# Hymba layer: latent attention and S5 state-space branches, GLU, normalised output

A Trainium2 kernel in Tile, and a series of changes to it. Each change is traced through the code, then its result is given.

A first phase walks the 16 token tiles in pairs, normalises and transposes them, and multiplies by split hi/lo weights on the TensorEngine, leaving z, u and gate values in DRAM tiles. Between those blocks, `step` advances generators that build the rope and S5 tables on the VectorEngine within a metered `BUDGET`. The second phase is one loop over `t`: each unit of query block and head goes through `scores`, `expo`, `norm`, `transp` and `av` at the lags `NLAG`, `LAG` and `AVLAG`, while `s5_pre` and `s5_post` advance the S5 group generators at the steps given by `PLACE`. A third phase, `mixer`, applies GELU, the GLU, both gates, the output matmuls and the final normalisation. Tile derives all semaphores from the tiles' reads and writes, so the traced order of writes and reads, and the slot count of each pool tag, are what the kernel itself has to get right.

## The inputs

The reference program's inputs, by name, type and shape:

~~~text
x: float32 [1, 2048, 1024]
positions: int32 [1, 2048]
pre_norm_g: float32 [1, 1024]
w_in: float32 [1, 1024, 1984]
q_norm_g: float32 [1, 256]
w_uq: float32 [1, 256, 768]
kv_norm_g: float32 [1, 128]
w_ukv: float32 [1, 128, 1024]
attn_out_g: float32 [1, 512]
s5_lam_re: float32 [1, 2, 32, 64]
s5_lam_im: float32 [1, 2, 32, 64]
s5_log_dt: float32 [1, 2, 32]
s5_b_re: float32 [1, 2, 32, 64, 16]
s5_b_im: float32 [1, 2, 32, 64, 16]
s5_c_re: float32 [1, 2, 32, 16, 64]
s5_c_im: float32 [1, 2, 32, 16, 64]
s5_d: float32 [1, 512]
w_glu: float32 [1, 512, 512]
b_glu: float32 [1, 512]
ssm_out_g: float32 [1, 512]
w_out: float32 [1, 1024, 1024]
post_norm_g: float32 [1, 1024]
~~~

## The kernel

This version passes the check below. Parts that the changes do not touch are left out, as marked.

~~~python
import math
from contextlib import ExitStack
import numpy as np
import concourse.bass as bass
import concourse.tile as tile
from concourse import mybir
from concourse.masks import make_identity
from concourse._compat import with_exitstack
F32 = mybir.dt.float32
F32R = mybir.dt.float32r
BF16 = mybir.dt.bfloat16
I32 = mybir.dt.int32
AF = mybir.ActivationFunctionType
ALU = mybir.AluOpType
AX = mybir.AxisListType
PSUM = bass.MemoryType.PSUM
DRAM = bass.MemoryType.DRAM
P = 128
SEQ = 2048
DM = 1024
KD = DM // P
NT = SEQ // P
NH = 4
QR = 256
ROPE = 64
HALF = ROPE // 2
NZ = 448
NG = 32
GH = 16
T = 8
NC = SEQ // T
EPS = 1e-6
SCALE = (128 + 64) ** -0.5
MAGIC = 1.5 * 2.0 ** 23
TWO_PI = 2.0 * math.pi
# ... lines 36 to 41 left out
GELU_C = math.sqrt(2.0 / math.pi)
GELU_A = 0.044715
BUDGET = 1800
MANUAL = {mybir.EngineType.PE, mybir.EngineType.Activation, mybir.EngineType.DVE, mybir.EngineType.Pool, mybir.EngineType.SP}
def f32(a):
    return a.bitcast(F32)
class Metered:
    def __init__(self, eng):
        self.eng, self.n = eng, 0
    def __getattr__(self, name):
        f = getattr(self.eng, name)
        def call(out, *a, **k):
            self.n += 60 + math.prod(out.shape[1:])
            return f(out, *a, **k)
        return call
class Scratch:
    def __init__(self, pool, shape, tag):
        self.pool, self.shape, self.tag = pool, list(shape), tag
    def __call__(self):
        n = math.prod(self.shape[1:])
        t = self.pool.tile([P, 32 if n <= 32 else 512], F32, tag=self.tag, name=self.tag)[:, :n]
        return t.rearrange("p (a b) -> p a b", b=self.shape[2]) if len(self.shape) == 3 else t
# ... lines 64 to 95 left out
def exp_of(eng, sc, pool, out, x):
# ... lines 97 to 108 left out
    e = pool.tile(sc.shape, I32, tag="expi", name="expi")
# ... lines 110 to 113 left out
def bc(ap, dims):
    return ap.to_broadcast(dims)
@with_exitstack
def tile_hymba(ctx, tc, x, pos, inv_freq, pre_g, w_in, q_g, w_uqT, w_uqr, kv_g, w_ukT, w_uv, attn_g,
# ... lines 118 to 121 left out
    V, A, G, PE, SP = nc.vector, nc.scalar, nc.gpsimd, nc.tensor, nc.sync
    xv = x.rearrange("(c s) d -> s c d", s=NT)
    ov = out.rearrange("(c s) d -> s c d", s=NT)
    dram = ctx.enter_context(tc.tile_pool(name="dram", bufs=1, space=DRAM))
    con = ctx.enter_context(tc.tile_pool(name="con", bufs=1))
    sm = ctx.enter_context(tc.tile_pool(name="sm", bufs=4))
    u_d = dram.tile([8, NG // 4, 2, 4 * GH, P], F32, tag="u_d", name="u_d")
    g_d = dram.tile([NT, P, 8, P], F32, tag="g_d", name="g_d")
    z_d = dram.tile([NT, P, NZ], F32, tag="z_d", name="z_d")
    o_d = dram.tile([NT, P, NH, P], F32, tag="o_d", name="o_d")
    y_d = dram.tile([8, NG // 4, 2, 4 * GH, P], F32, tag="y_d", name="y_d")
    k_d = dram.tile([NG, GH, 2 * T + 1, GH], F32, tag="k_d", name="k_d")
    ident = con.tile([P, P], F32, tag="ident", name="ident")
    make_identity(nc, ident)
    nhalf = con.tile([P, 4], F32, tag="nhalf", name="nhalf")
    G.memset(nhalf, -0.5)
    kvg = con.tile([P, 1], F32, tag="kvg", name="kvg")
    kvgs = con.tile([P, 1], F32, tag="kvgs", name="kvgs")
    qg = con.tile([P, 2], F32, tag="qg", name="qg")
    qgs = con.tile([P, 2], F32, tag="qgs", name="qgs")
    preg = con.tile([P, KD], F32, tag="preg", name="preg")
    def small_consts():
        SP.dma_start(kvg, kv_g)
        V.tensor_scalar(kvgs, kvg, SCALE, None, ALU.mult)
        SP.dma_start(qg, q_g)
        V.tensor_scalar(qgs, qg, SCALE, None, ALU.mult)
    def rsqrt_of(ss, n, scale, eps=EPS):
        v = sm.tile([P, n], F32, tag=f"rv{n}", name="rv")
        r = sm.tile([P, n], F32, tag=f"rr{n}", name="rr")
        V.tensor_scalar(v, ss, scale, eps, ALU.mult, ALU.add)
        G.tensor_tensor(r, v, nhalf[:, :n], ALU.pow)
        return r
    def split(hi, lo, src, scale=None):
        if scale is None:
            A.activation(hi, src, AF.Copy)
            V.tensor_tensor(lo, src, f32(hi), ALU.subtract)
        else:
            A.activation(hi, src, AF.Copy, scale=scale)
            V.scalar_tensor_tensor(lo, src, scale, f32(hi), ALU.mult, ALU.subtract)
    def mm3(ps, ahi, alo, bhi, blo, first, last):
        PE.matmul(ps, ahi, bhi, start=first, stop=False)
        PE.matmul(ps, ahi, blo, start=False, stop=False)
        PE.matmul(ps, alo, bhi, start=False, stop=last)
    midp = ctx.enter_context(tc.tile_pool(name="mid", bufs=1, side="right"))
    ropec = midp.tile([P, NT, HALF], F32, tag="ropec", name="ropec")
    ropes = midp.tile([P, NT, 2, HALF], F32, tag="ropes", name="ropes")
    F, n_tab = {}, 0
    for nm, m in ([("qr", T), ("qi", T)] + [(f"bt{i}", GH) for i in range(3)] + [("br", GH), ("bi", GH)]
                  + [(f"ct{i}", GH) for i in range(3)] + [(f"aa{i}", 16) for i in range(4)]
                  + [("bc", 16), ("bs", 16), ("rt", 1)]):
        F[nm] = 4 * n_tab, m
        n_tab += m
    tab_d = dram.tile([P, NG // 4, 4 * n_tab], F32, tag="tab_d", name="tab_d")
    ph1, ph1a, ph1b, ph1g = (ExitStack() for _ in range(4))
    def pool(st, name, bufs, **kw):
        return st.enter_context(tc.tile_pool(name=name, bufs=bufs, reuse_waits="tile", **kw))
    wp = {"z": pool(ph1a, "wpa", 1)}
    wp["u"] = wp["z"]
    stg = pool(ph1, "stg", 8, side="right")
    jp = pool(ph1, "jp", 1, side="right")
    hp = pool(ph1, "hp", 1, side="right")
    hh = hp.tile([P, KD, 2, P], F32R, tag="hh", name="hh")
    hl = hp.tile([P, KD, 2, P], F32R, tag="hl", name="hl")
    wp["gs"] = pool(ph1, "wpc", 1, side="right")
    wp["ga"] = pool(ph1g, "wpb", 1, side="right")
    s5t = pool(ph1g, "s5t", 7, side="right")
    xp = pool(ph1b, "xp", 2, side="right")
    s5p = pool(ph1b, "s5p", 1, side="right")
    psT = pool(ph1, "psT", 2, space=PSUM)
    psZ = pool(ph1, "psZ", 5, space=PSUM)
    psK = pool(ph1, "psK", 1, space=PSUM)
    BLK = [("z", 0, NZ), ("u", 960, 512), ("ga", 448, 512), ("gs", 1472, 512)]
    wh, wl = {}, {}
    def load_raw(nm, c0, n, k):
        ring, tag = (stg, "st") if k % 4 == 3 else (s5t, "sc")
        raw = ring.tile([P, 512], F32, tag=tag, name=f"raw_{nm}{k}")
        SP.dma_start(raw[:, :n], w_in[k * P:(k + 1) * P, c0:c0 + n])
        return raw
    def split_w(nm, n, k, raw):
        if nm not in wh:
            wh[nm] = wp[nm].tile([P, KD, n], F32R, tag=f"wh_{nm}", name=f"wh_{nm}")
            wl[nm] = wp[nm].tile([P, KD, n], F32R, tag=f"wl_{nm}", name=f"wl_{nm}")
        split(wh[nm][:, k, :], wl[nm][:, k, :], raw[:, :n], preg[:, k:k + 1])
    def load_w(nm, c0, n, ks=range(KD)):
        for k in ks:
            split_w(nm, n, k, load_raw(nm, c0, n, k))
    def load_x(s):
        xt = xp.tile([P, DM], F32, tag="xt", name=f"xt{s}")
        SP.dma_start(xt, xv[s])
        return xt
    def norm_x(xt):
        junk = jp.tile([P, DM], BF16, tag="junk", name="junk")
        ss = sm.tile([P, 1], F32, tag="ss", name="ss")
        A.activation(junk, xt, AF.Square, accum_out=ss)
        r = rsqrt_of(ss, 1, 1.0 / DM)
        V.tensor_scalar(xt, xt, r, None, ALU.mult)
    def turn(xt, t):
        pts = []
        for j in range(2):
            pt = psT.tile([P, 4, P], F32, tag="pt", name="pt")
            for k in range(4):
                PE.transpose(pt[:, k, :], xt[:, (4 * j + k) * P:(4 * j + k + 1) * P], ident)
            pts.append(pt)
        for j in range(2):
            split(hh[:, 4 * j:4 * j + 4, t, :], hl[:, 4 * j:4 * j + 4, t, :], pts[j])
    def gemm(nm, n, t, between=None):
        ps = psZ.tile([P, 512], F32, tag="z", name=f"z_{nm}")
# ... lines 229 to 233 left out
    def do_z(s, between=None):
        ps = gemm("z", NZ, s % 2, between)
        z = stg.tile([P, 512], F32, tag="st", name="zst")
        A.activation(z[:, :NZ], ps[:, :NZ], AF.Copy)
        junk = jp.tile([P, DM], BF16, tag="junk", name="junk")
        ss = sm.tile([P, 2], F32, tag="ss2", name="ss2")
        A.activation(junk[:, :256], z[:, 0:256], AF.Square, accum_out=ss[:, 0:1])
        A.activation(junk[:, 256:384], z[:, 256:384], AF.Square, accum_out=ss[:, 1:2])
        v = sm.tile([P, 2], F32, tag="rv2", name="rv")
        r = sm.tile([P, 2], F32, tag="rr2", name="rr")
# ... lines 244 to 249 left out
    def gemm_t(nm, half):
        ps = psZ.tile([P, 2, 2, P], F32, tag="z", name=f"z_{nm}")
# ... lines 252 to 257 left out
    def do_u(s, half):
        ps = gemm_t("u", half)
        st = stg.tile([P, 2, 2, P], F32, tag="st", name="ust")
# ... lines 261 to 265 left out
    def do_gate(s, nm, half, k):
        ps = gemm_t(nm, half)
        t = stg.tile([P, 2, 2, P], F32, tag="tt", name="tt", bufs=2)
        A.activation(t, ps, AF.Tanh, scale=0.5)
        st = stg.tile([P, 2, 2, P], F32, tag="st", name="gst")
# ... lines 271 to 273 left out
    VM = Metered(V)
    def rope_tables():
        pi = s5p.tile([P, NT], I32, tag="pi", name="pi")
        pf = s5p.tile([P, NT], F32, tag="pf", name="pf")
        SP.dma_start(pi, pos)
        V.tensor_copy(pf, pi)
        inv = s5p.tile([P, HALF], F32, tag="inv", name="inv")
        SP.dma_start(inv, bc(inv_freq, [P, HALF]))
        sc = Scratch(s5t, [P, NT, HALF], "sc")
        ang, r = sc(), sc()
        d = [P, NT, HALF]
        VM.tensor_tensor(ang, bc(pf.unsqueeze(2), d), bc(inv.unsqueeze(1), d), ALU.mult)
        yield from reduce_angle(VM, sc, r, ang)
        yield from sincos(VM, sc, ropes[:, :, 1, :], ropec, r)
        VM.tensor_scalar(ropes[:, :, 0, :], ropes[:, :, 1, :], -1.0, None, ALU.mult)
    def s5_params():
        e = VM
        sc = Scratch(s5t, [P, NG], "scs")
        def new(tag, m=1):
            return s5p.tile([P, NG] + ([m] if m > 1 else []), F32, tag=tag, name=tag)
        def store(nm, ap):
            o, m = F[nm]
            G.dma_start(tab_d[:, :, o:o + 4 * m], ap.rearrange("p (q g) m -> p q (g m)", g=4))
        def neg(src, m):
            t_ = Scratch(s5t, [P, NG, m], "sc")()
            e.tensor_scalar(t_, src, -1.0, None, ALU.mult)
            return t_
# ... lines 301 to 376 left out
        idx = {nm: s5p.tile([P, 16], F32, tag="idx" + nm, name="idx") for nm in "ab"}
# ... lines 378 to 382 left out
        for nm, src in (("b", ph2), ("a", ph32)):
# ... lines 384 to 406 left out
            if nm == "b":
                store("bs", so)
                store("bc", co)
            else:
                store("aa3", so)
                store("aa2", co)
                store("aa1", neg(so, 16))
                store("aa0", neg(co, 16))
            yield
        br, bi = new("br", GH), new("bi", GH)
        d = [P, NG, GH]
        def cm(orr, oi, ar, ai, xr_, xi_):
            ar, ai = bc(ar.unsqueeze(2), d), bc(ai.unsqueeze(2), d)
            t1 = sg()
            e.tensor_tensor(orr, xr_, ar, ALU.mult)
            yield
            e.tensor_tensor(t1, xi_, ai, ALU.mult)
            yield
            e.tensor_tensor(orr, orr, t1, ALU.subtract)
            yield
            e.tensor_tensor(oi, xr_, ai, ALU.mult)
# ... lines 428 to 434 left out
        SP.dma_start(rawi, b_im)
        yield from wait_steps(2)
        yield from cm(br, bi, fr, fi, rawr, rawi)
        store("br", br)
        store("bi", bi)
        yield
        x1, x2 = sg(), sg()
        yield from cm(x1, x2, ep_r, ep_i, br, bi)
        store("bt1", x1)
        store("bt2", x2)
# ... lines 445 to 448 left out
        store("bt0", neg(x2, GH))
        yield from wait_steps(2)
        pc = psK.tile([P, 4, P], F32, tag="k", name="pc")
        rawn = neg(rawi, GH)
        yield from wait_steps(1)
        for n in range(4):
            w = slice(8 * n, 8 * n + 8)
            for j, (l_, r_) in enumerate(((br, rawr), (bi, rawn))):
                PE.matmul(pc[:, n, :], l_[:, w, :].rearrange("p g h -> p (g h)"),
                          r_[:, w, :].rearrange("p g h -> p (g h)"), start=j == 0, stop=j == 1)
        dsk = s5p.tile([P, 4], F32, tag="dsk", name="dsk")
        SP.dma_start(dsk, s5_d)
        yield from wait_steps(2)
        cst = Scratch(s5t, [P, 4, P], "sc")()
        for n in range(4):
            e.scalar_tensor_tensor(cst[:, n, :], ident, dsk[:, n:n + 1], pc[:, n, :], ALU.mult, ALU.add)
        for j in range(8):
            w = slice(GH * j, GH * j + GH)
            SP.dma_start(k_d[j::8, :, T, :].rearrange("n i h -> i n h"), cst[w, :, w])
        yield
        x1, x2 = sg(), sg()
        yield from cm(x1, x2, lbr, lbi, rawr, rawi)
        store("ct0", x1)
        store("ct2", neg(x1, GH))
        store("ct1", neg(x2, GH))
        yield
    def tables():
        yield from rope_tables()
        yield from s5_params()
    gen = tables()
    def wait_steps(n):
        for _ in range(n):
            VM.n += BUDGET
            yield
    def step():
        VM.n -= BUDGET
        while VM.n < 0 and next(gen, "end") != "end":
            pass
    def blocks(s):
        pair = [(do_u, (s, 0)), (do_u, (s, 1)), (do_gate, (s, "ga", 0, 0)), (do_gate, (s, "ga", 1, 2)),
                (do_gate, (s, "gs", 0, 4)), (do_gate, (s, "gs", 1, 6))]
        x1 = xs[1]
        z0, z1 = [(do_z, (s, (lambda: turn(x1, 1)) if s <= 2 else None))], [(do_z, (s + 1,))]
        for f, a in z0 + z1 + pair if s in (0, NT - 2) else z0 + pair + z1:
            f(*a)
            yield
    def absorbed():
        uq = [s5t.tile([P, 512], F32, tag="sc", name=f"uqT{j}") for j in range(2)]
        ukT = s5t.tile([P, 512], F32, tag="sc", name="ukT")
# ... lines 498 to 502 left out
        for k in range(2):
            pw = psZ.tile([P, 512], F32, tag="z", name="pw")
            for h in range(NH):
                o = (h % 2) * 256 + k * P
                PE.matmul(pw[:, h * P:(h + 1) * P], uq[h // 2][:, o:o + P], ukT[:, h * P:(h + 1) * P], start=True, stop=True)
            pws.append(pw)
        yield
        raw = stg.tile([P, 2, 256], F32, tag="st", name="rawq")
        SP.dma_start(raw, w_uqr)
        yield
        for k in range(2):
            split(wab_h[:, k, :], wab_l[:, k, :], pws[k], qg[:, k:k + 1])
            split(wqr_h[:, k, :], wqr_l[:, k, :], raw[:, k, :], qgs[:, k:k + 1])
        yield
    xt = xp.tile([P, DM], F32, tag="xt", name="xt0")
    halves = [slice(0, 512), slice(512, DM)]
    for c in halves:
        SP.dma_start(xt[:, c], xv[0][:, c])
    SP.dma_start(preg, pre_g)
    raws = [load_raw(*BLK[0], k) for k in range(4)]
    xs = [xt, load_x(1)]
    ss = sm.tile([P, 2], F32, tag="ss2", name="ss")
    junk = jp.tile([P, DM], BF16, tag="junk", name="junk")
    for j, c in enumerate(halves):
        A.activation(junk[:, c], xt[:, c], AF.Square, accum_out=ss[:, j:j + 1])
    v, r = (sm.tile([P, 1], F32, tag=f"r{x_}1", name=f"r{x_}") for x_ in "vr")
# ... lines 529 to 532 left out
    for k in range(2):
        split_w("z", NZ, k, raws[k])
    turn(xt, 0)
    for k in range(2, 4):
        split_w("z", NZ, k, raws[k])
    load_w(*BLK[0], range(4, 5))
    norm_x(xs[1])
    load_w(*BLK[0], range(5, KD))
    for s in range(0, NT, 2):
        last = s + 2 == NT
        blk = blocks(s)
        for n in range(4 if last else 8):
            next(blk)
            if s == 0 and n == 0:
                load_w(*BLK[1])
                small_consts()
            if not last and n == 0:
                xs = [load_x(s + 2), load_x(s + 3)]
            if s == 0 and n in (1, 2):
                load_w(*BLK[1 + n])
            if not last and n in ((4, 5) if s == 0 else (1, 2)):
                norm_x(xs[n - (4 if s == 0 else 1)])
            if n == 7 and s == 0:
                turn(xs[0], 0)
            elif n >= 6 and s > 0:
                turn(xs[n - 6], n - 6)
            if s > 0:
                step()
    assert next(gen, "end") == "end"
    ph1b.close()
    ph1a.close()
    ph2, ph2s, ph2q, s5x = (ExitStack() for _ in range(4))
    vp = pool(ph2, "vp", 1)
    kn_h = vp.tile([P, NT, P], F32R, tag="kn_h", name="kn_h")
    kn_l = vp.tile([P, NT, P], F32R, tag="kn_l", name="kn_l")
    wuv = vp.tile([P, 512], F32, tag="wuv", name="wuv")
# ... lines 569 to 572 left out
    kT_h = kp.tile([P, SEQ], F32R, tag="kT_h", name="kT_h")
    kT_l = kp.tile([P, SEQ], F32R, tag="kT_l", name="kT_l")
    krS = kp.tile([P, SEQ], F32R, tag="krS", name="krS")
    def keys(q):
        t4 = slice(4 * q, 4 * q + 4)
        c = slice(q * 512, q * 512 + 512)
        zk = stg.tile([P, 4, P], F32, tag="st", name="zk")
        zr = stg.tile([P, 4, 2, HALF], F32, tag="st", name="zr")
        SP.dma_start(zk, z_d[t4, :, 256:384].rearrange("s c d -> c s d"))
        SP.dma_start(zr.rearrange("p s a b -> p s (a b)"), z_d[t4, :, 384:448].rearrange("s c d -> c s d"))
        yield
        kr2 = stg.tile([P, 4, 2, ROPE], F32, tag="st", name="kr2")
        kab = stg.tile([P, 2, 4, 2, HALF], F32, tag="tt", name="kab", bufs=2)
        V.tensor_tensor(kab[:, 0], zr, bc(ropec[:, t4, :].unsqueeze(2), [P, 4, 2, HALF]), ALU.mult)
        G.tensor_tensor(kab[:, 1], zr[:, :, ::-1, :], ropes[:, t4], ALU.mult)
        d2 = [P, 4, 2, ROPE]
        G.tensor_tensor(kr2, bc(kab[:, 0].rearrange("p s a b -> p s (a b)").unsqueeze(2), d2),
                        bc(kab[:, 1].rearrange("p s a b -> p s (a b)").unsqueeze(2), d2), ALU.add)
        A.activation(kn_h[:, t4, :], zk, AF.Copy)
        yield
        pt = psT.tile([P, 512], F32, tag="pt", name="ptk")
        for i in range(4):
            PE.transpose(pt[:, i * P:(i + 1) * P], zk[:, i, :], ident)
        split(kT_h[:, c], kT_l[:, c], pt)
        V.tensor_tensor(kn_l[:, t4, :], zk, f32(kn_h[:, t4, :]), ALU.subtract)
        yield
        pr = psZ.tile([P, 512], F32, tag="z", name="ptr")
        for i in range(4):
            PE.transpose(pr[:, i * P:(i + 1) * P], kr2[:, i].rearrange("p a b -> p (a b)"), ident)
        A.activation(krS[:, c], pr, AF.Copy)
        V.tensor_tensor(krS[64:P, c], pr[64:P, :], f32(krS[64:P, c]), ALU.subtract)
        yield
    zqs = {}
    def load_zq(b):
        zqs[b] = qt_p.tile([P, 2, QR], F32, tag="zq", name="zq")
        SP.dma_start(zqs[b], z_d[2 * b:2 * b + 2, :, 0:QR].rearrange("s c d -> c s d"))
    def qprep(b, ps_pool, tg):
# ... lines 610 to 614 left out
        pt = ps_pool.tile([P, 512], F32, tag=tg, name="ptq")
# ... lines 616 to 620 left out
        zh = qt_p.tile([P, 2, 256], F32R, tag="zh", name="zh")
        zl = qt_p.tile([P, 2, 256], F32R, tag="zl", name="zl")
# ... lines 623 to 628 left out
        def nope(h):
            qo[h] = qp.tile([P, 4, 256], F32R, tag="qo", name=f"qo{b}_{h}")
            ps = ps_pool.tile([P, 512], F32, tag=tg, name="psq")[:, 0:256]
# ... lines 632 to 638 left out
        def rope(t):
            s = 2 * b + t
            ps = ps_pool.tile([P, 512], F32, tag=tg, name="psr")
# ... lines 642 to 647 left out
            ta = qt_p.tile(d, F32, tag="ta", name="ta")
            tb = qt_p.tile(d, F32, tag="tb", name="tb")
            V.tensor_tensor(ta, pv, bc(ropec[:, s, :].unsqueeze(1).unsqueeze(1), d), ALU.mult)
            V.tensor_tensor(tb, pv[:, :, ::-1, :], bc(ropes[:, s, :, :].unsqueeze(1), d), ALU.mult)
            q2 = qt_p.tile([P, NH, 2, ROPE], F32, tag="qd", name="qd", bufs=2)
# ... lines 653 to 657 left out
        def rope_turn(t):
            pt = ps_pool.tile([P, NH, P], F32, tag=tg, name="ptr2")
# ... lines 660 to 671 left out
    def both(*gens):
# ... lines 673 to 680 left out
        return out
    def run(g, n):
        for _ in range(n):
            next(g)
# ... lines 685 to 695 left out
    run(ks[1], 1)
    run(ks[2], 1)
    ph1g.close()
    qp = pool(ph2s, "qp", 6)
    qt_p = pool(ph2q, "qt", 1)
    wab_h = qt_p.tile([P, 2, 512], F32R, tag="wab_h", name="wab_h")
    wab_l = qt_p.tile([P, 2, 512], F32R, tag="wab_l", name="wab_l")
    wqr_h = qt_p.tile([P, 2, 256], F32R, tag="wqr_h", name="wqr_h")
    wqr_l = qt_p.tile([P, 2, 256], F32R, tag="wqr_l", name="wqr_l")
    run(ab, 1)
    q0 = qprep(0, psZ, "z")
    next(q0)
    run(ks[2], 1)
    next(blk)
    run(ks[1], 2)
    run(ks[3], 1)
    V.tensor_scalar(wuv, wuv, kvg, None, ALU.mult)
    run(ab, 1)
    run(q0, 1)
    run(ks[2], 1)
    run(ks[3], 1)
    run(q0, 1)
    next(blk)
    run(ks[2], 1)
    run(q0, 1)
    run(q0, 1)
    run(ks[3], 1)
    run(q0, 1)
    run(q0, 1)
    run(ks[3], 1)
    run(q0, 1)
    run(q0, 1)
    qo0 = []
    def q0run():
        qo0.append((yield from q0))
    both(q0run())
    ph1.close()
    s1 = pool(s5x, "s1", 1, side="right")
    s2 = pool(s5x, "s2", 1, side="right")
    psP = pool(ph2, "psP", 2, space=PSUM)
    psA = pool(ph2, "psA", 1, space=PSUM)
# ... lines 737 to 740 left out
    Gt = [s1.tile([P, 2 * NC + 2], F32, tag=f"G{i}", name=f"G{i}") for i in range(2)]
    Xm = [s1.tile([P, 2, NC], F32, tag=f"X{i}", name=f"X{i}") for i in range(2)]
    Bm = [s1.tile([P, 4, 2, 32], F32, tag=f"Bm{i}", name=f"Bm{i}") for i in range(2)]
# ... lines 744 to 746 left out
    def s5_load(q):
        tb = s1.tile([P, 4 * n_tab], F32, tag="tab", name=f"tab{q}", bufs=2)
        SP.dma_start(tb, tab_d[:, q, :])
        def fld(nm, n=1):
            o, m = F[nm]
            ap = tb[:, o:o + 4 * m * n]
            return ap.rearrange("p (r g m) -> p g r m", r=n, g=4) if n > 1 else ap.rearrange("p (g m) -> p g m", g=4)
# ... lines 754 to 756 left out
    def u_load(q):
        f = S5[q]
        f["u"] = s1.tile([P, 2, 4, P], F32, tag="u4", name=f"u4_{q}")
# ... lines 760 to 762 left out
    U = [s1.tile([P, 2, 4, P], F32R, tag=f"u{x_}", name=f"u{x_}") for x_ in "hl"]
    M = [s1.tile([P, 4, P], F32R, tag=f"m{x_}", name=f"m{x_}") for x_ in "hl"]
# ... lines 765 to 777 left out
        def q4(q):
            return bc(q.unsqueeze(1).unsqueeze(3), d)
        def c4(c):
            return bc(c.unsqueeze(2), d)
        return tile_.rearrange("p a (s h) -> p a s h", h=GH), q4(q_r), c4(c1), q4(q_i), c4(c2)
    def two(eng, tile_, tmp, *o):
        t4, q1, c1, q2, c2 = ops4(tile_, *o)
        eng.tensor_tensor(t4, q1, c1, ALU.mult)
        eng.tensor_tensor(ops4(tmp, *o)[0], q2, c2, ALU.mult)
    def v_build(q, i):
        f = S5[q]
        vt = s2.tile([P, 2, P], F32, tag="v", name="v", bufs=6)
        tmp = s2.tile([P, 2, P], F32, tag="tmp", name="tmp", bufs=2)
# ... lines 791 to 794 left out
    def b_build(q):
        for p_, c in ((slice(0, 64), slice(0, GH)), (slice(64, P), slice(GH, 32))):
            G.tensor_copy(Bm[q % 2][p_, :, :, c], S5[q]["bb"][p_])
        yield
    def k_build(q):
        f = S5[q]
        bm = Bm[q % 2]
        pk = psM.tile([P, 512], F32, tag="m", name="pk")
# ... lines 803 to 806 left out
        ks = s2.tile([P, P], F32, tag="ks", name="ks")
# ... lines 808 to 813 left out
        m3 = s1.tile([P, 4, P], F32, tag="m3", name="m3")
# ... lines 815 to 818 left out
    def in_time(t):
        return t.rearrange("p r (c a) -> p r a c", a=2)
    def of_tiles(t):
        return t.rearrange("p r (a c) -> p r a c", a=2)
    def group(g):
        q, i = divmod(g, 4)
        f = S5[q]
        uh, ul = (t_[:, :, i] for t_ in U)
        wt = s2.tile([P, 2, P], F32, tag="w", name="w")
        tmp = s2.tile([P, 2, P], F32, tag="tmp", name="tmp", bufs=2)
# ... lines 829 to 834 left out
        t3 = s2.tile([P, 3, 16, 16], F32, tag="t3", name="t3", bufs=2)
        t3b = s2.tile([P, 2, 16, 16], F32, tag="t3b", name="t3b")
        d = [P, 2, 16, 16]
        def b4(t):
            return bc(t[:, i, :].unsqueeze(1).unsqueeze(1), d)
        G.tensor_tensor(t3[:, 0:2], bc(f["aa"][:, i, 1:3, :].unsqueeze(3), d), b4(f["bc"]), ALU.mult)
        G.tensor_tensor(t3b, bc(f["aa"][:, i, 0:2, :].unsqueeze(3), d), b4(f["bs"]), ALU.mult)
        yield "pre"
        yield "post"
        G.tensor_tensor(t3[:, 0:2], t3[:, 0:2], t3b, ALU.add)
        t3 = t3.rearrange("p a b c -> p a (b c)")
        yield "pre"
        pw = psM.tile([P, 512], F32, tag="m", name="pw2")
        for ri in range(2):
            PE.transpose(pw[:, ri * P:(ri + 1) * P], wt[:, ri, :], ident)
        wh_, wl_ = (s2.tile([P, 256], F32R, tag=x_, name=x_) for x_ in ("wTh", "wTl"))
        split(wh_, wl_, pw[:, 0:256])
        yield "post"
        A.activation(t3[:, 2, :], t3[:, 0, :], AF.Copy, scale=-1.0)
        yield "pre"
        yield "post"
        yield "pre"
        px = psM.tile([P, 2, NC], F32, tag="m", name="px")
# ... lines 858 to 863 left out
        ta = s2.tile(d, F32, tag="ta", name="ta")
        tb = s2.tile(d, F32, tag="tb", name="tb")
# ... lines 866 to 882 left out
        hc = s2.tile(d, F32, tag="hc", name="hc")
        tb2 = s2.tile(d, F32, tag="tb2", name="tb2")
# ... lines 885 to 893 left out
        py = psY.tile([P, 2, P], F32, tag="y", name="py")
# ... lines 895 to 901 left out
        if i == 0:
            f["y"] = s1.tile([P, 2, 4, P], F32, tag="y4", name=f"y4_{q}")
        A.activation(f["y"][:, :, i, :], py, AF.Copy)
        if i == 3:
            for s8 in range(8):
                SP.dma_start(y_d[s8, q].rearrange("a (g h) c -> h (a g) c", g=4),
                             f["y"][s8 * GH:(s8 + 1) * GH].rearrange("h a g c -> h (a g) c"))
        yield "end"
    S5_0 = 3
    START = [S5_0]
    for g_ in range(NG):
        START.append(START[-1] + (6 if g_ in (20, 21) else 7))
    PLACE = {t_: (g_, t_ - START[g_]) for g_ in range(NG) for t_ in range(START[g_], START[g_ + 1])}
    V_AT = [0, 1, 3, 4]
    live, extra = [], []
    def s5_pre(t):
        if t == -1:
            s5_load(0)
            u_load(0)
            extra.append(u_split(0, 0))
        if t in V_AT:
            extra.append(v_build(0, V_AT.index(t)))
        if t == 1:
            extra.append(b_build(0))
        if t == V_AT[3] + 2:
            extra.append(k_build(0))
        g, o = PLACE.get(t, (-1, 0))
        if g >= 0:
            q, i = divmod(g, 4)
            if o == 0:
                live.append(group(g))
                if i == 0 and q < 7:
                    s5_load(q + 1)
            if i == 1 and o == 3:
                extra.append(u_split(q, 1))
            if i == 1 and o == (4 if q == 0 else 0):
                extra.append(m_split(q))
            if q > 0 and i == 0 and o == 1:
                extra.append(k_build(q))
            if q < 7:
                if i == 1 and o == 5:
                    u_load(q + 1)
                if o == 5:
                    extra.append(v_build(q + 1, i))
                if i == 2 and o == 4:
                    extra.append(b_build(q + 1))
                if i == 3 and o == 4:
                    extra.append(u_split(q + 1, 0))
        for x_ in list(extra):
            if next(x_, "end") == "end":
                extra.remove(x_)
        for x_ in live:
            next(x_)
    def s5_post(t):
        for x_ in list(live):
            if next(x_) == "end":
                live.remove(x_)
    def scores(qo, st, i):
# ... lines 960 to 962 left out
        ps = psS.tile([P, 512], F32, tag="s", name="sc")
# ... lines 964 to 970 left out
    def expo(st, i):
        qt, kb = i % 2, i // 2
        e = ep.tile([P, 512], F32, tag="e", name="e")
        A.activation(e, st.pop("s"), AF.Exp, bias=st["nm"][:, qt, kb:kb + 1], accum_out=st["L"][:, qt, kb:kb + 1])
        st["e"][qt, kb] = e
    def stats(st):
        nm, L = st["nm"], st["L"]
        d = [P, 2, 4]
        m = sm.tile([P, 2], F32, tag="m", name="m")
        V.tensor_reduce(m, nm, AX.X, ALU.min)
        f = sm.tile(d, F32, tag="f", name="f")
# ... lines 982 to 986 left out
        t = sm.tile([P, 2], F32, tag="lt", name="lt")
# ... lines 988 to 991 left out
    def norm(st, i, eng):
        qt, kb = i % 2, i // 2
        e, f = st["e"][qt, kb], st["f"][:, qt, kb:kb + 1]
        if eng == "V":
            V.tensor_scalar(e, e, f, None, ALU.mult)
        elif eng == "G":
            G.tensor_tensor(e, e, bc(f, [P, 512]), ALU.mult)
        else:
            A.activation(e, e, AF.Copy, scale=f)
    def transp(st, j, tail=None):
        pt = (psX if tail and j % 3 == 2 else psP).tile([P, 2, 2, P], F32, tag="p", name="pt2")
# ... lines 1003 to 1007 left out
        if tail is None:
            hi = pp.tile([P, 512], F32R, tag="phi", name="phi")
            lo = pp.tile([P, 512], F32R, tag="plo", name="plo")
        else:
            hi = pp.tile([P, 512], F32R, tag="phi" if j % 2 else "plo", name="phi")
            lo = ep.tile([P, 512], F32R, tag="e", name="plo")
# ... lines 1014 to 1017 left out
    def av(st, j):
        if j == 0:
            st["av"] = psA.tile([P, 256], F32, tag="av", name="av")
        hi, lo = st["p"].pop(j)
        for kk in range(2):
            kt = 2 * j + kk
            w = slice(kk * 256, (kk + 1) * 256)
            o = st["av"]
            PE.matmul(o, kn_h[:, kt, :], hi[:, w], start=kt == 0, stop=False)
            PE.matmul(o, kn_l[:, kt, :], hi[:, w], start=False, stop=False)
            PE.matmul(o, kn_h[:, kt, :], lo[:, w], start=False, stop=kt == NT - 1)
        if j == 7:
            st["avs"] = op.tile([P, 256], F32, tag="avs", name="avs", bufs=1)
            A.activation(st["avs"], st["av"], AF.Copy)
    def unit_out(b, h, st):
        ps = psQ.tile([P, 512], F32, tag="q", name="po")[:, 0:256]
        PE.matmul(ps, wuv[:, h * P:(h + 1) * P], st["avs"], start=True, stop=True)
        o = op.tile([P, 2, P], F32, tag="o", name="o")
# ... lines 1036 to 1039 left out
    def out_weights():
# ... lines 1041 to 1043 left out
        def load_w3(n):
            raws.append(rawp.tile([P, DM], F32, tag="raw", name="raw"))
            if n < 2:
                SP.dma_start(raws[n].rearrange("p (k c) -> p k c", k=2),
                             w_glu[2 * n * P:2 * (n + 1) * P, :].rearrange("(k p) c -> p k c", p=P))
            elif n < KD + 2:
                SP.dma_start(raws[n], w_out[(n - 2) * P:(n - 1) * P, :])
        load_w3(0)
        load_w3(1)
        ga = wp3.tile([P, KD], F32, tag="ga", name="ga")
        SP.dma_start(ga[:, 0:4], attn_g)
        SP.dma_start(ga[:, 4:8], ssm_g)
        halfc = wp3.tile([P, 1], F32, tag="halfc", name="halfc")
        G.memset(halfc, 0.5)
        hb = wp3.tile([P, 4], F32, tag="hb", name="hb")
        SP.dma_start(hb, b_glu)
        ones = wp3.tile([P, 1], F32, tag="ones", name="ones")
        G.memset(ones, 1.0)
        wg_h = wp3.tile([P, 4, 512], F32R, tag="wg_h", name="wg_h")
        wg_l = wp3.tile([P, 4, 512], F32R, tag="wg_l", name="wg_l")
        W3.update(hb=hb, ones=ones, wg_h=wg_h, wg_l=wg_l)
        for k in range(KD):
            wo_h[k] = wp3.tile([P, DM], F32R, tag=f"woh{k}", name=f"woh{k}")
            wo_l[k] = wp3.tile([P, DM], F32R, tag=f"wol{k}", name=f"wol{k}")
        yield
        yield
        for n in range(KD + 2):
            k = n - 2
            if n < 2:
                hi, lo = (w[:, 2 * n:2 * n + 2, :].rearrange("p k c -> p (k c)") for w in (wg_h, wg_l))
            else:
                hi, lo = wo_h[k], wo_l[k]
            sc = halfc if n < 2 else ga[:, k:k + 1]
            for c in (slice(0, 512), slice(512, DM)):
                A.activation(hi[:, c], raws[n][:, c], AF.Copy, scale=sc)
                G.tensor_tensor(raws[n][:, c], raws[n][:, c], bc(sc, [P, 512]), ALU.mult)
                G.tensor_tensor(lo[:, c], raws[n][:, c], f32(hi[:, c]), ALU.subtract)
                if n == 1 and c.start:
                    for w, f in ((ga[:, 0:4], 0.5), (ga[:, 4:8], 0.125), (hb, 0.5)):
                        V.tensor_scalar(w, w, f, None, ALU.mult)
# ... lines 1084 to 1086 left out
    def mixer():
        hb, ones, wg_h, wg_l = (W3[n] for n in ("hb", "ones", "wg_h", "wg_l"))
        yp = pool(ctx, "yp", 2, side="right")
        tp = pool(ctx, "tp", 2, side="right")
        og = [pool(ctx, "og0", 1, side="right")]
        ps3 = pool(ctx, "ps3", 2, space=PSUM, side="right")
        lp = {}
        def half(ap, h):
            return ap[:, 2 * h:2 * h + 2].rearrange("p a t c -> p (a t c)")
        def load_y(m):
            a, s8 = divmod(2 * m, 8)
            y = yp.tile([P, 4, 2, P], F32, tag="y", name="y")
# ... lines 1099 to 1102 left out
        def load_og(d):
            pl, m = og[d["m"] % 2], d["m"]
            d["o"] = pl.tile([P, 4, 2, P], F32, tag="o", name="o")
            d["g"] = pl.tile([P, 8, 2, P], F32, tag="g", name="g")
# ... lines 1107 to 1109 left out
        def gelu(d):
            ys = [half(d["y"], h) for h in range(2)]
            ts = [tp.tile([P, 512], F32, tag="t", name="t") for h in range(2)]
            def cubic(h):
                A.activation(ts[h], ys[h], AF.Square)
                V.scalar_tensor_tensor(ts[h], ts[h], 1.0 / GELU_A, ys[h], ALU.add, ALU.mult)
            def gate(h):
                V.scalar_tensor_tensor(ys[h], ts[h], 1.0, ys[h], ALU.add, ALU.mult)
# ... lines 1118 to 1125 left out
            for nm in ("yh", "yl"):
                d[nm] = tp.tile([P, 4, 2, P], F32R, tag=nm, name=nm, bufs=2 if nm == "yh" else 1)
# ... lines 1128 to 1136 left out
        def glu(d, ob):
            j = ob % 2
            if j == 0:
                d["pg"].append(ps3.tile([P, 2, 2 * P], F32, tag="pg", name="pg"))
# ... lines 1141 to 1144 left out
        def part(d, src, h, c):
            if "ah" not in d:
                for nm in ("ah", "al"):
                    d[nm] = lp["a", d["m"] % 2].tile([P, 8, 2, P], F32R, tag=nm, name=nm)
            return *(half(d[nm][:, c:c + 4], h) for nm in ("ah", "al")), half(src, h)
        def hi(p_):
            A.activation(p_[0], p_[2], AF.Copy)
        def lo(p_):
            V.tensor_tensor(p_[1], p_[2], f32(p_[0]), ALU.subtract)
        def squares(d, src, h, scale):
            q = tp.tile([P, 2, 2 * P], F32, tag="sq", name="sq")
            A.activation(q.rearrange("p a c -> p (a c)"), half(src, h), AF.Square, scale=scale)
            return q
        def summed(d, sq):
            acc = tp.tile([P, 2 * P], F32, tag="acc", name="acc")
# ... lines 1160 to 1162 left out
        def attn(d):
# ... lines 1164 to 1172 left out
            yield
            hi(ps[1])
            lo(ps[0])
            yield
            lo(ps[1])
            yield
        def ssm(d):
            ys, gs = ([half(d["y"], h) for h in range(2)], [half(d["g"], 2 + h) for h in range(2)])
            vs = [tp.tile([P, 2, 2 * P], F32, tag="v", name="v") for h in range(2)]
            def tanh(h):
                for j in range(2):
                    A.activation(vs[h][:, j, :], d["pg"][h][:, j, :], AF.Tanh, scale=0.5,
                                 bias=hb[:, 2 * h + j:2 * h + j + 1])
            def gate(h):
                V.scalar_tensor_tensor(ys[h], vs[h].rearrange("p a c -> p (a c)"), 1.0, ys[h], ALU.add, ALU.mult)
                V.tensor_tensor(gs[h], ys[h], gs[h], ALU.mult)
            tanh(0)
# ... lines 1190 to 1193 left out
            ps = [part(d, d["g"][:, 4:8], h, 4) for h in range(2)]
            hi(ps[0])
            sq = [squares(d, d["y"], 0, 0.25)]
            gate(1)
# ... lines 1198 to 1205 left out
        def factors(d):
            ss = ps3.tile([P, 4], F32, tag="ss", name="ss", bufs=1)
# ... lines 1208 to 1212 left out
        PARTS, LAST = [(0, 512), (512, DM)], [(0, 512), (512, 768), (768, DM)]
        def wout_mm(d, t, cs):
            c = slice(*cs)
            d["po"] = []
            for br in range(2):
                po = lp["ps"].tile([P, 512], F32, tag="o", name="po")[:, 0:c.stop - c.start]
                for k in range(4 * br, 4 * br + 4):
                    mm3(po, d["ah"][:, k, t, :], d["al"][:, k, t, :], wo_h[k][:, c], wo_l[k][:, c], k % 4 == 0, k % 4 == 3)
                d["po"].append(po)
        def comb(d, t, cs):
            if cs[0] == 0:
                d["res"][t] = (lp["res"].tile([P, DM], F32, tag="res", name="res"),
                               sm.tile([P, 4], F32, tag="ss2", name="ss2"), [])
            res, s2_, sums = d["res"][t]
            c, w = slice(*cs), slice(0, cs[1] - cs[0])
            u = lp["u"].tile([P, 512], F32, tag="u", name="u")[:, w]
            r = d["r"]
            A.activation(u, d["po"][0], AF.Copy, scale=r[:, 2 * t:2 * t + 1])
            V.scalar_tensor_tensor(u, d["po"][1], r[:, 2 * t + 1:2 * t + 2], u, ALU.mult, ALU.add)
            jk = lp["u"].tile([P, 512], BF16, tag="jk", name="jk", bufs=1)[:, w]
            new = s2_[:, len(sums):len(sums) + 1]
            A.activation(jk, u, AF.Square, scale=DM ** -0.5, accum_out=new)
            V.tensor_tensor(res[:, c], u, postg[:, c], ALU.mult)
            if sums:
                V.scalar_tensor_tensor(new, sums[-1], EPS if len(sums) == 1 else 0.0, new, ALU.add, ALU.add)
            sums.append(new)
        def post(d, t):
            res, _, sums = d["res"].pop(t)
            s = 2 * d["m"] + t
            r = sm.tile([P, 1], F32, tag="rr1", name="rr")
            G.tensor_tensor(r, sums[-1], nhalf[:, :1], ALU.pow)
            yield
            for j, cs in enumerate(LAST if s == NT - 1 else PARTS):
                c = slice(*cs)
                V.scalar_tensor_tensor(res[:, c], res[:, c], r, d["x", t][:, c], ALU.mult, ALU.add)
                if s == NT - 1:
                    (A if j == 1 else SP).dma_start(ov[s][:, c], res[:, c])
            if s < NT - 1:
                SP.dma_start(ov[s], res)
            yield
        def load_x3(d, t):
            d["x", t] = lp["xr"].tile([P, DM], F32, tag="xr", name="xr")
            SP.dma_start(d["x", t], xv[2 * d["m"] + t])
        def stage(g):
            if g is not None:
                next(g, None)
        NP = NT // 2
# ... lines 1260 to 1289 left out
        postg = pool(ctx, "pg", 1).tile([P, DM], F32, tag="postg", name="postg")
# ... lines 1291 to 1296 left out
        for n in range(NP):
# ... lines 1298 to 1309 left out
            if n == 0:
                for _ in range(2):
                    next(gm)
                    next(ga_)
            comb(d, 0, PARTS[0])
            if p_:
                stage(p_)
            stage(ge)
            stage(ga_)
            wout_mm(d, 0, PARTS[1])
            stage(gm)
            stage(ge)
            stage(gm)
            stage(ga_)
            stage(ge)
            stage(gm)
            stage(ga_)
            stage(ge)
            stage(gm)
            stage(ga_)
            comb(d, 0, PARTS[1])
            stage(gm)
            stage(ga_)
            p_ = post(d, 0)
            stage(p_)
            wout_mm(d, 1, PARTS[0])
            stage(p_)
            stage(ge)
            stage(ge)
            comb(d, 1, PARTS[0])
            for cs in (LAST if n == NP - 1 else PARTS)[1:]:
                wout_mm(d, 1, cs)
                comb(d, 1, cs)
# ... lines 1343 to 1351 left out
    NU = len(units)
# ... lines 1353 to 1355 left out
    NLAG, LAG, AVLAG = 9, 11, 2
    QOFF = {0, 1, 2, 4, 5, 6}
    s5_pre(-1)
    p3 = None
    TAIL = [[(0, "V"), (1, "A"), (2, "G"), (3, "G")], [(k, "G") for k in range(4, 8)]]
    for t in range(8 * NU + LAG + AVLAG + 2):
        n, i = divmod(t, 8)
        if n >= 1 and i == 0 and n - 1 < NU:
            run(sts[n - 1]["stats"], 1)
        if t < 8 * NU and t >= NLAG:
            norm(sts[(t - NLAG) // 8], (t - NLAG) % 8, "A" if late is None else "V")
        s5_pre(t)
        if n < NU:
            b, h = units[n]
            if i == 0:
                sts[n] = dict(e={}, p={}, nm=sm.tile([P, 2, 4], F32, tag="nm", name="nm"),
                              L=sm.tile([P, 2, 4], F32, tag="L", name="L"))
            scores(qo[b][h], sts[n], i)
        m, j = divmod(t - LAG, 8)
        lo = transp(sts[m], j, p3) if 0 <= m < NU else None
        if n < NU:
            expo(sts[n], i)
            if t == 8 * NU - 1:
                V.tensor_tensor(lo[0], lo[1], f32(lo[2]), ALU.subtract)
                lo = None
            if i == 7:
                sts[n]["stats"] = stats(sts[n])
                run(sts[n]["stats"], 1)
        if lo is not None:
            V.tensor_tensor(lo[0], lo[1], f32(lo[2]), ALU.subtract)
        if t == 8 * NU - 1:
            norm(sts[NU - 2], 7, "V")
        elif 0 <= t - 8 * NU < len(TAIL):
            for k, eng in TAIL[t - 8 * NU]:
                norm(sts[NU - 1], k, eng)
        m, j = divmod(t - LAG - AVLAG, 8)
        if 0 <= m < NU:
            av(sts[m], j)
        m, j = divmod(t - LAG - AVLAG - 1, 8)
        if 0 <= m < NU and j == 7:
            unit_out(*units[m], sts.pop(m))
        s5_post(t)
        if n < NU and b + 1 < 8:
            k = 8 * h + i
            if k == 0:
                qb, qn = qprep(b + 1, psQ, "q"), 0
            held = qn % 2 == 1
            if qb and (held if i == 4 else i != 5 and PLACE.get(t, (0, 0))[1] in QOFF):
                qn += 1
# ... lines 1405 to 1428 left out
_OUTS = [((SEQ, DM), "float32")]
# ... lines 1430 to 1461 left out
def build(nc, arrays):
    args = [nc.dram_tensor(f"in_{k}_dram", a.shape, mybir.dt.from_np(a.dtype), kind="ExternalInput").ap()
            for k, a in arrays.items()]
    outs = [nc.dram_tensor(f"out_{i}_dram", shape, mybir.dt.from_np(np.dtype(dtype)), kind="ExternalOutput").ap()
# ... lines 1466 to 1477 left out
~~~

## The check

Each version is built for the chip and then run in the instruction-level simulator with its race detector on. The run must end, and the outputs must be finite and agree with the reference within bounds. A version can fail by a data race (a PSUM bank conflict among them), a semaphore race, a deadlock, NaN or inf, wrong values, a read of memory that it has not written, or a refusal by the build. The simulator fills memory that was never written with NaN and refuses most reads of bytes that still belong to an earlier tile. Tile gives a tile its slot at its first write; tiles of one tag take their slots in the order in which the code first writes them, while other ready work may be reordered; a deadlock over slots is found when the kernel is built.

## Change 1, to the kernel above

~~~diff
--- before.py
+++ after.py
@@ -514,6 +514,9 @@
             split(wab_h[:, k, :], wab_l[:, k, :], pws[k], qg[:, k:k + 1])
             split(wqr_h[:, k, :], wqr_l[:, k, :], raw[:, k, :], qgs[:, k:k + 1])
         yield
+    warm = psK.tile([P, 4, P], F32, tag="k", name="warm")
+    for n in range(24):
+        PE.transpose(warm[:, n % 4, :], ident, ident)
     xt = xp.tile([P, DM], F32, tag="xt", name="xt0")
     halves = [slice(0, 512), slice(512, DM)]
     for c in halves:
@@ -530,10 +533,9 @@
     G.tensor_tensor(r, v, nhalf[:, :1], ALU.pow)
     for c in halves:
         V.tensor_scalar(xt[:, c], xt[:, c], r, math.sqrt(DM), ALU.mult, ALU.mult)
-    for k in range(2):
-        split_w("z", NZ, k, raws[k])
+    split_w("z", NZ, 0, raws[0])
     turn(xt, 0)
-    for k in range(2, 4):
+    for k in range(1, 4):
         split_w("z", NZ, k, raws[k])
     load_w(*BLK[0], range(4, 5))
     norm_x(xs[1])
@@ -912,7 +914,7 @@
     for g_ in range(NG):
         START.append(START[-1] + (6 if g_ in (20, 21) else 7))
     PLACE = {t_: (g_, t_ - START[g_]) for g_ in range(NG) for t_ in range(START[g_], START[g_ + 1])}
-    V_AT = [0, 1, 3, 4]
+    V_AT = [2, 4, 5, 7]
     live, extra = [], []
     def s5_pre(t):
         if t == -1:
@@ -1317,17 +1319,12 @@
             stage(ge)
             stage(ga_)
             wout_mm(d, 0, PARTS[1])
-            stage(gm)
-            stage(ge)
-            stage(gm)
-            stage(ga_)
-            stage(ge)
-            stage(gm)
-            stage(ga_)
-            stage(ge)
-            stage(gm)
-            stage(ga_)
-            comb(d, 0, PARTS[1])
+            for j, g_ in enumerate((gm, ge, gm, ga_, ge, gm, ga_, ge, gm, ga_)):
+                if n == 0 and j == 4:
+                    comb(d, 0, PARTS[1])
+                stage(g_)
+            if n > 0:
+                comb(d, 0, PARTS[1])
             stage(gm)
             stage(ga_)
             p_ = post(d, 0)
~~~

The change adds 24 transposes of ident into a psK tile, moves one z-weight split behind turn, delays the first v_build calls through V_AT, and runs one comb earlier in the mixer's first pass. Two things are to be checked: whether every v tile and M that the first groups read is written before those reads, and whether the moved comb finds d["po"] and d["r"] complete.

`V_AT = [2, 4, 5, 7]` starts the four `v_build` generators of q = 0, while `group(0)` to `group(3)` are created at t = 3, 10, 17 and 24; `s5_pre` steps `extra` before `live`. `v_build(0, 0)` gets up to five steps, at t = 2 to 6, before `group(0)` can pass the printed yields ahead of `px`, and `py` comes after `px`. The six `v` slots hold these four tiles and the two begun at t = 8 and 15. `if t == V_AT[3] + 2:` moves with the list, so `k_build(0)` begins at t = 9. `m_split(0)` keeps t = 14, hence M keeps its place. The gap of 5 is the one q = 5 already has, because group 20 lasts 6 steps.

At j == 4 `comb(d, 0, PARTS[1])` follows `wout_mm(d, 0, PARTS[1])`, which rebuilt `d["po"]`; the next `wout_mm` stands behind `post(d, 0)`. `comb(d, 0, PARTS[0])` already read the same two columns of `d["r"]`.

`warm` has no reader and is traced before `pc`, so it gives psK's slot back. All z splits still precede the first `do_z`.

Verdict: it passes the check.

Result: the version passed the check.

## Change 2, on top of change 1

~~~diff
--- before.py
+++ after.py
@@ -514,9 +514,38 @@
             split(wab_h[:, k, :], wab_l[:, k, :], pws[k], qg[:, k:k + 1])
             split(wqr_h[:, k, :], wqr_l[:, k, :], raw[:, k, :], qgs[:, k:k + 1])
         yield
-    warm = psK.tile([P, 4, P], F32, tag="k", name="warm")
-    for n in range(24):
-        PE.transpose(warm[:, n % 4, :], ident, ident)
+    def keys(q):
+        t4 = slice(4 * q, 4 * q + 4)
+        c = slice(q * 512, q * 512 + 512)
+        zk = stg.tile([P, 4, P], F32, tag="st", name="zk")
+        zr = stg.tile([P, 4, 2, HALF], F32, tag="st", name="zr")
+        SP.dma_start(zk, z_d[t4, :, 256:384].rearrange("s c d -> c s d"))
+        SP.dma_start(zr.rearrange("p s a b -> p s (a b)"), z_d[t4, :, 384:448].rearrange("s c d -> c s d"))
+        yield
+        kr2 = stg.tile([P, 4, 2, ROPE], F32, tag="st", name="kr2")
+        kab = stg.tile([P, 2, 4, 2, HALF], F32, tag="tt", name="kab", bufs=2)
+        V.tensor_tensor(kab[:, 0], zr, bc(ropec[:, t4, :].unsqueeze(2), [P, 4, 2, HALF]), ALU.mult)
+        G.tensor_tensor(kab[:, 1], zr[:, :, ::-1, :], ropes[:, t4], ALU.mult)
+        d2 = [P, 4, 2, ROPE]
+        G.tensor_tensor(kr2, bc(kab[:, 0].rearrange("p s a b -> p s (a b)").unsqueeze(2), d2),
+                        bc(kab[:, 1].rearrange("p s a b -> p s (a b)").unsqueeze(2), d2), ALU.add)
+        A.activation(kn_h[:, t4, :], zk, AF.Copy)
+        yield
+        pt = psT.tile([P, 512], F32, tag="pt", name="ptk")
+        for i in range(4):
+            PE.transpose(pt[:, i * P:(i + 1) * P], zk[:, i, :], ident)
+        split(kT_h[:, c], kT_l[:, c], pt)
+        V.tensor_tensor(kn_l[:, t4, :], zk, f32(kn_h[:, t4, :]), ALU.subtract)
+        yield
+        pr = psZ.tile([P, 512], F32, tag="z", name="ptr")
+        for i in range(4):
+            PE.transpose(pr[:, i * P:(i + 1) * P], kr2[:, i].rearrange("p a b -> p (a b)"), ident)
+        A.activation(krS[:, c], pr, AF.Copy)
+        V.tensor_tensor(krS[64:P, c], pr[64:P, :], f32(krS[64:P, c]), ALU.subtract)
+        yield
+    def run(g, n):
+        for _ in range(n):
+            next(g)
     xt = xp.tile([P, DM], F32, tag="xt", name="xt0")
     halves = [slice(0, 512), slice(512, DM)]
     for c in halves:
@@ -533,9 +562,10 @@
     G.tensor_tensor(r, v, nhalf[:, :1], ALU.pow)
     for c in halves:
         V.tensor_scalar(xt[:, c], xt[:, c], r, math.sqrt(DM), ALU.mult, ALU.mult)
-    split_w("z", NZ, 0, raws[0])
+    for k in range(2):
+        split_w("z", NZ, k, raws[k])
     turn(xt, 0)
-    for k in range(1, 4):
+    for k in range(2, 4):
         split_w("z", NZ, k, raws[k])
     load_w(*BLK[0], range(4, 5))
     norm_x(xs[1])
@@ -707,26 +737,19 @@
     run(ab, 1)
     q0 = qprep(0, psZ, "z")
     next(q0)
-    run(ks[2], 1)
     next(blk)
-    run(ks[1], 2)
-    run(ks[3], 1)
+    run(ks[2], 2)
     V.tensor_scalar(wuv, wuv, kvg, None, ALU.mult)
     run(ab, 1)
     run(q0, 1)
-    run(ks[2], 1)
     run(ks[3], 1)
     run(q0, 1)
     next(blk)
-    run(ks[2], 1)
-    run(q0, 1)
     run(q0, 1)
     run(ks[3], 1)
-    run(q0, 1)
-    run(q0, 1)
+    run(q0, 2)
     run(ks[3], 1)
-    run(q0, 1)
-    run(q0, 1)
+    run(q0, 3)
     qo0 = []
     def q0run():
         qo0.append((yield from q0))
@@ -914,7 +937,7 @@
     for g_ in range(NG):
         START.append(START[-1] + (6 if g_ in (20, 21) else 7))
     PLACE = {t_: (g_, t_ - START[g_]) for g_ in range(NG) for t_ in range(START[g_], START[g_ + 1])}
-    V_AT = [2, 4, 5, 7]
+    V_AT = [0, 1, 3, 4]
     live, extra = [], []
     def s5_pre(t):
         if t == -1:
@@ -1361,6 +1384,9 @@
             run(sts[n - 1]["stats"], 1)
         if t < 8 * NU and t >= NLAG:
             norm(sts[(t - NLAG) // 8], (t - NLAG) % 8, "A" if late is None else "V")
+        m, j = divmod(t - LAG - AVLAG, 8)
+        if 0 <= m < NU and j == 7:
+            av(sts[m], j)
         s5_pre(t)
         if n < NU:
             b, h = units[n]
@@ -1386,7 +1412,7 @@
             for k, eng in TAIL[t - 8 * NU]:
                 norm(sts[NU - 1], k, eng)
         m, j = divmod(t - LAG - AVLAG, 8)
-        if 0 <= m < NU:
+        if 0 <= m < NU and j < 7:
             av(sts[m], j)
         m, j = divmod(t - LAG - AVLAG - 1, 8)
         if 0 <= m < NU and j == 7:
~~~

The change removes the warm transposes, defines keys and run earlier, restores V_AT and the split order, re-spaces the calls that advance ks and q0, and issues each unit's last av before s5_pre. Two things are to be checked: whether st["p"] entry 7 is complete when the moved av pops it, and whether every ks generator still writes its part of kT_h, kT_l and krS before scores.

The last `av` of unit m runs at t = 8m + 7 + 11 + 2 = 8m + 20. `transp` for j = 7 runs at t = 8m + 18, and the subtraction into its low half ends that same pass, two passes earlier. `av` for j = 6 ran at 8m + 19. Entry 7 is complete when it is popped.

A `keys` generator has four yields: its third step writes `kT_h`, `kT_l` and `kn_l`, its fourth writes `krS`. `run` calls a bare `next`, so a fifth step would raise. In the version it starts from, `ks[1]` gets `run(ks[1], 1)` and then `run(ks[1], 2)`, so at most one step precedes these. With `run(ks[1], 2)` deleted it stops after two at most, and `kT_h[:, 512:1024]` is never written. `ks[2]` and `ks[3]` now get three steps, which leaves `krS[:, 1024:2048]` unwritten as well.

Key blocks are taken as `i // 2`, so block 1 is met before blocks 2 and 3. `kT_h` was allocated after `ph1a.close()`, in space the first phase gave back, and `scores` reads bytes there that no key ever replaced.

Verdict: it reads memory that it has not written, or goes out of bounds.

Result: the version read memory that it had not written, or went out of bounds.

~~~text
RuntimeError: Attempt to read data for sbuf tensor kT_h_4138 (id: 396) accessed memory that's potentially conflicting with
  - wl_u_255 (line 203, id: 44)
~~~

## Change 3, to the kernel above

~~~diff
--- before.py
+++ after.py
@@ -1073,14 +1073,11 @@
                 hi, lo = (w[:, 2 * n:2 * n + 2, :].rearrange("p k c -> p (k c)") for w in (wg_h, wg_l))
             else:
                 hi, lo = wo_h[k], wo_l[k]
-            sc = halfc if n < 2 else ga[:, k:k + 1]
             for c in (slice(0, 512), slice(512, DM)):
-                A.activation(hi[:, c], raws[n][:, c], AF.Copy, scale=sc)
-                G.tensor_tensor(raws[n][:, c], raws[n][:, c], bc(sc, [P, 512]), ALU.mult)
+                A.activation(hi[:, c], raws[n][:, c], AF.Copy)
                 G.tensor_tensor(lo[:, c], raws[n][:, c], f32(hi[:, c]), ALU.subtract)
                 if n == 1 and c.start:
-                    for w, f in ((ga[:, 0:4], 0.5), (ga[:, 4:8], 0.125), (hb, 0.5)):
-                        V.tensor_scalar(w, w, f, None, ALU.mult)
+                    V.tensor_scalar(hb, hb, 0.5, None, ALU.mult)
                 yield
             if n + 2 < KD + 2:
                 load_w3(n + 2)
@@ -1181,7 +1178,7 @@
             vs = [tp.tile([P, 2, 2 * P], F32, tag="v", name="v") for h in range(2)]
             def tanh(h):
                 for j in range(2):
-                    A.activation(vs[h][:, j, :], d["pg"][h][:, j, :], AF.Tanh, scale=0.5,
+                    A.activation(vs[h][:, j, :], d["pg"][h][:, j, :], AF.Tanh, scale=0.25,
                                  bias=hb[:, 2 * h + j:2 * h + j + 1])
             def gate(h):
                 V.scalar_tensor_tensor(ys[h], vs[h].rearrange("p a c -> p (a c)"), 1.0, ys[h], ALU.add, ALU.mult)
~~~

The change stores the GLU and output weights without their scale factors and halves the scale of the GLU's tanh. Two things are to be checked: whether tanh with scale 0.25 and the halved hb receives the same argument as with the scaled wg_h and wg_l, and whether attn_g, ssm_g and the factors 0.5 and 0.125 still enter the products of wout_mm.

`halfc` holds 0.5 and scaled both `wg_h` and `wg_l` for n < 2. With g for the product of the unscaled GLU weights, `tanh` received 0.5 · (0.5 · g) + `hb`. Now `d["pg"]` holds g itself, the scale is 0.25, and `hb` is still halved once at n == 1. The argument is again 0.25 · g + `hb`, so this place holds.

For n >= 2 the factor `sc` was `ga[:, k:k + 1]`: columns 0 to 3 came from `attn_g` times 0.5, columns 4 to 7 from `ssm_g` times 0.125. It entered `wo_h` through `scale=sc` and `wo_l` through the multiply by `bc(sc, [P, 512])`. Both are deleted for every n, so `wo_h[k]` and `wo_l[k]` now split the raw rows of `w_out`.

`wout_mm` multiplies the unchanged `ah` and `al` by these, and `comb` applies the unchanged `d["r"]`. The attention product is 2 times and the SSM product 8 times too large, besides the lost gains per channel. The normalisation in `post` cancels a common factor, but neither the 4:1 shift between the branches nor the gains, so the output is wrong.

Verdict: it gives wrong values.

Result: the version gave wrong values.

~~~text
output 0 (1, 2048, 1024): relative error 1.391e-01 (under 2e-2 is asked for); farthest at (0, 1491, 929): 1.3015151023864746 for 2.532083749771118
~~~
